# A change to a kernel

A Trainium2 kernel in raw Bass. Each change is traced through the code before it is run; then its result is given, and at the end why.

## The inputs

From the reference program:

~~~python
D_MODEL = 1024
BATCH = 1
SEQ = 512
DEPTH = 4
DEC_BATCH = 8
DEC_SEQ = 1
PAST_LEN = 1024
PAGE_SIZE = 128
N_MIXERS = 3
N_NSA = (DEPTH + 2) // 3
N_GDN = (DEPTH + 1) // 3
N_LRU = DEPTH // 3
NSA_DH = 64
NSA_HEADS = D_MODEL // NSA_DH
NSA_HPG = 4
NSA_KV = NSA_HEADS // NSA_HPG
NSA_Q = NSA_HEADS * NSA_DH
NSA_KVW = NSA_KV * NSA_DH
NSA_IN = NSA_Q + 6 * NSA_KVW + 3 * NSA_HEADS
ROT_DIM = NSA_DH // 4
ROPE_THETA = 500000.0
L_CMP = 32
L_SEL = 64
N_SEL = 16
WINDOW = 512
Q_BLOCK = 128
GDN_DK = 128
GDN_DV = 128
GDN_HEADS = D_MODEL // GDN_DV
GDN_QK = GDN_HEADS * GDN_DK
GDN_VW = GDN_HEADS * GDN_DV
GDN_CONV = 4
GDN_CONV_CH = 2 * GDN_QK + GDN_VW
GDN_IN = GDN_CONV_CH + GDN_VW + 2 * GDN_HEADS
GDN_CHUNK = 64
D_RNN = D_MODEL
LRU_BLOCKS = 8
LRU_BW = D_RNN // LRU_BLOCKS
LRU_CONV = 4
LRU_C = 8.0
D_FF = ((8 * D_MODEL // 3 + 127) // 128) * 128
FFN_CONV = 3
EPS = 1e-6
NEG = -1e30
FORCE = 1e4
kernel_name = 'nsa_gdn_rglru_hybrid_step'
~~~

The reference program's inputs, by name, type and shape:

~~~text
x_prompt: float32 [1, 512, 1024]
x_sample: float32 [8, 1, 1024]
cache_nsa_cmp: float32 [2, 80, 128, 2, 4, 64]
cache_nsa_sel: float32 [2, 80, 128, 2, 4, 64]
state_nsa_win: float32 [2, 8, 512, 2, 4, 64]
state_gdn_S: float32 [1, 8, 8, 128, 128]
state_gdn_conv: float32 [1, 8, 3, 3072]
state_lru_h: float32 [1, 8, 1024]
state_lru_conv: float32 [1, 8, 3, 1024]
state_ffn_conv: float32 [4, 8, 2, 5632]
page_table: int32 [8, 8]
norm_mix_g: float32 [4, 1024]
norm_ffn_g: float32 [4, 1024]
norm_final_g: float32 [1024]
nsa_w_in: float32 [2, 1024, 2608]
nsa_cmp_pe: float32 [2, 2, 32, 64]
nsa_cmp_w: float32 [2, 2, 32, 64, 64]
nsa_w_out: float32 [2, 1024, 1024]
gdn_w_in: float32 [1, 1024, 4112]
gdn_conv_w: float32 [1, 4, 3072]
gdn_A_log: float32 [1, 8]
gdn_dt_bias: float32 [1, 8]
gdn_norm_g: float32 [1, 128]
gdn_w_out: float32 [1, 1024, 1024]
lru_w_in: float32 [1, 1024, 2048]
lru_conv_w: float32 [1, 4, 1024]
lru_conv_b: float32 [1, 1024]
lru_w_ga: float32 [1, 8, 128, 128]
lru_b_ga: float32 [1, 1024]
lru_w_gx: float32 [1, 8, 128, 128]
lru_b_gx: float32 [1, 1024]
lru_lambda: float32 [1, 1024]
lru_w_out: float32 [1, 1024, 1024]
ffn_w_in: float32 [4, 1024, 5632]
ffn_conv_w: float32 [4, 3, 5632]
ffn_w_out: float32 [4, 2816, 1024]
~~~

## The kernel

This version passes the check below. Parts that the changes do not touch are left out, as marked.

~~~python
from contextlib import ExitStack
import concourse.bass as bass
from concourse import mybir
F32 = mybir.dt.float32
F32R = mybir.dt.float32r
BF16 = mybir.dt.bfloat16
I32 = mybir.dt.int32
ACT = mybir.ActivationFunctionType
ALU = mybir.AluOpType
AX = mybir.AxisListType.X
P = 128
D = 1024
KT = D // P
T = 512
B = 8
N = T + B
# ... lines 17 to 20 left out
FT = DFF // P
CH = 128
# ... lines 23 to 38 left out
        self.eng, self.sem, self.n, self.at = eng, sem, 0, 0
    def did(self, ins):
        ins.then_inc(self.sem, 1)
        self.n += 1
    def settle(self):
        self.eng.wait_ge(self.sem, self.at + self.n)
# ... lines 45 to 54 left out
    def sb(self, name, shape, dt=F32):
        return self.ctx.enter_context(self.nc.sbuf_tensor(f"{self.prefix}_{name}_sb", shape, dt))
# ... lines 57 to 60 left out
    def ps(self, name, shape, dt=F32):
        return self.ctx.enter_context(self.nc.psum_tensor(f"{self.prefix}_{name}", shape, dt))
    def sem(self, name):
        self.sems.append(self.nc.alloc_semaphore(f"{self.prefix}_{name}"))
        return self.sems[-1]
class Squares:
    def __init__(self, sc, g, ps, added):
        self.g, self.ps, self.added = g, ps, added
# ... lines 69 to 104 left out
    def __init__(self, sc, g, gain, parts=None):
# ... lines 106 to 133 left out
class Weights:
    def __init__(self, sc, cols, raws, slots, place=None):
        self.raws, self.slots, self.cols = raws, slots, cols
# ... lines 137 to 176 left out
    def project_first(self, pe, out, norm, projected):
        for kt in range(KT):
# ... lines 179 to 181 left out
            part = slice(kt * P, (kt + 1) * P)
# ... lines 183 to 187 left out
    def load(self, sp, u, src, cols=None, parts=None):
# ... lines 189 to 202 left out
    def project(self, pe, u, out, norm):
        pe.wait_ge(self.lo_done, u + 1)
        for kt in range(KT):
            part = slice(kt * P, (kt + 1) * P)
# ... lines 207 to 209 left out
def load_stage(nc, d, g):
    with ExitStack() as ctx:
        sc = Scope(nc, ctx, "load")
        other = sc.sb("other_half", [P, 2, P])
        ones = sc.sb("ones", [P, P])
        ps = sc.ps("ps", [P, 2, 512])
# ... lines 216 to 218 left out
        turned = sc.sem("turned")
        squares = Squares(sc, g, ps, lambda act, m: act.wait_ge(x_in[m // 2], 16))
        block = ctx.enter_context(nc.Block())
        @block.sync
        def _(sp):
            for c in range(4):
                sp.dma_start(g.xt[:, 2 * c:2 * c + 2], d["x_t"][:, 2 * c:2 * c + 2]).then_inc(x_in[c], 16)
            sp.dma_start(g.const[:], d["consts"]).then_inc(loaded, 16)
            sp.dma_start(g.norm_g[:], d["norm_g"]).then_inc(loaded, 16)
            for g2 in range(2):
                here, there = slice(64 * g2, 64 * g2 + 64), slice(64 - 64 * g2, P - 64 * g2)
                for k, name in enumerate(("ident", "causal")):
                    a = CONST_AT[name][0]
                    sp.dma_start(other[here, k, :], d["consts"][there, a:a + P]).then_inc(turned, 16)
            sp.wait_ge(loaded, 32)
        @block.tensor
        def _(pe):
            pe.wait_ge(made, 1)
            squares.pe(pe, ones[:, :], False)
            squares.pe(pe, ones[:, :], True)
        @block.scalar
        def _(act):
            act.wait_ge(made, 1)
            for m in range(KT):
                squares.act(act, m)
            squares.root(act)
        @block.vector
        def _(dve):
            dve.memset(g.eps[:], EPS)
            dve.memset(g.bias_one[:], 1.0)
            dve.memset(ones[:], 1.0).then_inc(made, 1)
            for m in range(1, KT - 1):
                squares.dve(dve, m)
            squares.invert(dve)
            dve.wait_ge(loaded, 32)
            dve.tensor_copy(g.ident16[:, 0, :], g.ident)
            dve.tensor_copy(g.causal16[:, 0, :], g.causal)
            dve.wait_ge(turned, 64)
            dve.tensor_copy(g.ident16[:, 1, :], other[:, 0, :])
            dve.tensor_copy(g.causal16[:, 1, :], other[:, 1, :])
def ffn_stage(nc, d, o, g, layer):
    groups = ((0, 12), (12, 10))
    with ExitStack() as ctx:
        sc = Scope(nc, ctx, f"ffn{layer}")
# ... lines 263 to 269 left out
        state = sc.sb("state", [P, FT * 2, 2, B])
# ... lines 271 to 274 left out
        ps = sc.ps("ps", [P, 2, 2, 2, 512])
# ... lines 276 to 281 left out
        zeroed = sc.sem("zeroed")
# ... lines 283 to 290 left out
        stored = sc.sem("stored")
# ... lines 292 to 296 left out
        block = ctx.enter_context(nc.Block())
# ... lines 298 to 303 left out
        def pairs(eng, gi, pair):
# ... lines 305 to 312 left out
        def _(sp):
            def w_in_load(f, gi):
                s = f[1] % 2
                if not starts(f):
                    sp.wait_ge(lo_done, at(f, 1, 8 * gi - 1))
                src = d["ffn_w_in"][layer, bass.ds(at(f, 1, 0), 1)].rearrange("o p n -> p (o n)")
                sp.dma_start(raw[:, s], src).then_inc(raw_in[s], 16)
            for gi, (f0, n) in enumerate(groups):
                if gi:
                    w_in_load((0, f0), gi)
                else:
                    for c in range(4):
                        sp.dma_start(piece(raw[:, 0], c), piece(d["ffn_w_in"][layer, 0], c)).then_inc(piece_in[c], 16)
                w_in_load((0, f0 + 1), gi)
                if gi == 0:
                    sp.dma_start(conv_w[:], d["ffn_conv_w"][layer]).then_inc(small_in, 16)
                    sp.dma_start(state[:], d["ffn_state"][layer]).then_inc(small_in, 16)
                with sp.Fori(1, n // 2) as i:
                    w_in_load((i, f0), gi), w_in_load((i, f0 + 1), gi)
                for m in range(KT):
                    sp.wait_ge(lo_done, f0 + n + 8 * gi + m - 1)
                    sp.dma_start(raw[:, m % 2, 0:n * P], d["ffn_w_out"][layer, m, :, f0 * P:(f0 + n) * P]).then_inc(raw_in[m % 2], 16)
            sp.wait_ge(joined, FT)
            sp.dma_start(o["ffn_last"][layer], last[:]).then_inc(stored, 16)
            sp.dma_start(o["ffn_old"][layer], state[:, :, 1, :]).then_inc(stored, 16)
            sp.wait_ge(stored, 32)
        @block.gpsimd
        def _(pool):
            pool.wait_ge(lo_done, 6)
            for b in range(2 * B // 4):
                at = 2 * B // 4 * layer + b
                pool.dma_start(o["win_kept"][at // B, at % B], d["win_state"][at // B, at % B]).then_inc(kept, 16)
            pool.wait_ge(kept, 16 * (2 * B // 4))
# ... lines 346 to 394 left out
        def _(act):
            def split(gi, s, size, f=None, c=None):
# ... lines 397 to 399 left out
                act.activation(w_hi[:, s, 0:size], raw[:, s, 0:size], ACT.Copy).then_inc(hi_done, 1)
# ... lines 401 to 446 left out
        def _(dve):
            own = Steps(dve, dve_own)
            def split(s, size, count):
                dve.wait_ge(hi_done, count)
                dve.tensor_tensor(w_lo[:, s, 0:size], raw[:, s, 0:size], w_hi[:, s, 0:size], ALU.subtract).then_inc(lo_done, 1)
            dve.memset(pre[:, :, :, 0:2], 0.0).then_inc(zeroed, 1)
# ... lines 453 to 459 left out
            dve.wait_ge(zeroed, 1)
            def taps(f, vg):
# ... lines 462 to 471 left out
                dve.scalar_tensor_tensor(y[:, T:N], old[0], w[0], y[:, T:N], ALU.mult, ALU.add).then_inc(convolved, 1)
            def join(f, f0):
# ... lines 474 to 482 left out
                dve.tensor_tensor(flat(inner_lo[:, k, :]), product[:, :], flat(inner_hi[:, k, :]), ALU.subtract).then_inc(joined, 1)
# ... lines 484 to 506 left out
class OutProjection:
    def __init__(self, sc, g, ps, w, first, hi, lo):
        self.g, self.ps, self.w, self.first = g, ps, w, first
# ... lines 510 to 518 left out
    def lead(self, act, y, kt):
        act.activation(self.hi[:, kt, :], y[:, kt, :], ACT.Copy).then_inc(self.hi_done, 1)
    def rest(self, dve, y, kt):
        dve.wait_ge(self.hi_done, kt + 1)
        dve.tensor_tensor(self.lo[:, kt, :], y[:, kt, :], self.hi[:, kt, :], ALU.subtract).then_inc(self.lo_done, 1)
    def tile(self, pe, m, kt):
# ... lines 525 to 528 left out
        slot, part = (self.first + m) % self.w.slots, slice(kt * P, (kt + 1) * P)
        mm = three_products(pe, lambda h: self.ps[:, 2 * (m % 3) + h, 0:H], self.w.hi[:, slot, part],
                            self.w.lo[:, slot, part], self.hi[:, kt], self.lo[:, kt], kt == 0, kt == KT - 1)
# ... lines 532 to 584 left out
def lru_stage(nc, d, o, g):
    with ExitStack() as ctx:
        sc = Scope(nc, ctx, "lru")
        small = sc.sb("small", [P, KT, 8])
        state = sc.sb("state", [P, KT, 3, B])
# ... lines 590 to 596 left out
        t2 = sc.sb("t", [P, 2, N])
# ... lines 598 to 605 left out
        ps = sc.ps("ps", [P, 8, 512])
# ... lines 607 to 611 left out
        zeroed = sc.sem("zeroed")
# ... lines 613 to 625 left out
        stored = sc.sem("stored")
        block = ctx.enter_context(nc.Block())
        @block.sync
        def _(sp):
            def w_src(u):
                return d["lru_w_in"][u // 2, :, u % 2 * KT * P:(u % 2 + 1) * KT * P]
            w_in.load_pieces(sp, w_src)
            for u in range(1, 2 * KT):
                if u > 1:
                    w_in.load(sp, u, w_src(u))
                if u == 1:
                    sp.dma_start(small[:], d["lru_small"]).then_inc(small_in, 16)
                    sp.dma_start(state[:], d["lru_state"]).then_inc(small_in, 16)
                    sp.dma_start(h0[:], d["lru_h0"]).then_inc(small_in, 16)
                    sp.dma_start(w_gates[:], d["lru_w_gates"]).then_inc(small_in, 16)
            proj.load(sp, d["lru_w_out"])
            sp.wait_ge(finished, KT)
            sp.dma_start(o["lru_last"], last[:]).then_inc(stored, 16)
            sp.dma_start(o["lru_h"], hs[:, :, T - 1:N]).then_inc(stored, 16)
            sp.dma_start(o["lru_old"], state[:, :, 1:3, :]).then_inc(stored, 16)
            sp.wait_ge(stored, 48)
        @block.tensor
        def _(pe):
            def gate_products(n):
                pe.wait_ge(convolved, n + 1)
                if n >= 1:
                    pe.wait_ge(activated, n)
                for w in range(2):
                    for h in range(2):
                        mm = pe.matmul(ps[:, 4 + 2 * w + h, 0:H], w_gates[:, w, n, :],
                                       xc[:, n % 3, h * H:(h + 1) * H], start=True, stop=True)
                mm.then_inc(gates_done, 1)
            w_in.project_first(pe, lambda u, h: ps[:, 2 * u + h, 0:H], norm, projected)
            pe.wait_ge(small_in, 64)
            for n in range(1, KT):
                for w in range(2):
                    pe.wait_ge(copied, 2 * (n - 1) + w + 1)
                    w_in.project(pe, 2 * n + w, lambda h: ps[:, 2 * w + h, 0:H], norm).then_inc(projected, 1)
                gate_products(n - 1)
            gate_products(KT - 1)
            pe.wait_ge(copied, 2 * KT)
            proj.pe(pe, then=lambda: pe.wait_ge(activated, KT))
        @block.scalar
        def _(act):
# ... lines 670 to 674 left out
            act.activation(rtmp[:, 1, :], rtmp[:, 0, :], ACT.Exp, scale=-1.0).then_inc(exp_done, 1)
            def halves(ap):
                return ap.rearrange("p (h n) -> p h n", h=2)
            def gates(n):
# ... lines 679 to 687 left out
                act.activation(a[:, s, :], r[:, s, :], ACT.Exp, scale=rate[:, 1, n:n + 1]).then_inc(activated, 1)
                act.wait_ge(activated, n + 1)
                act.activation(gelu[:, n % 3, :], raw[:, n % 3, :], ACT.Gelu_apprx_tanh).then_inc(gelued, 1)
                act.activation(root[:, s, :], t2[:, s, :], ACT.Sqrt).then_inc(rooted, 1)
            for n in range(KT):
# ... lines 693 to 703 left out
                act.activation(halves(raw[:, n % 3, :]), ps[:, 2:4, 0:H], ACT.Copy).then_inc(copied, 1)
# ... lines 705 to 715 left out
        def _(dve):
            own = Steps(dve, dve_own)
            dve.memset(pre[:, :, 0:3], 0.0).then_inc(zeroed, 1)
# ... lines 719 to 721 left out
            dve.wait_ge(zeroed, 1)
# ... lines 723 to 773 left out
GH = 8
GR = 40
def gdn_project(nc, d, o, g, v):
    with ExitStack() as ctx:
        sc = Scope(nc, ctx, "gdnp")
        w_ab = sc.sb("w_ab", [P, KT, GR])
        taps_w = sc.sb("taps", [P, GH, 3, 4])
        state = sc.sb("state", [P, GH, 3, 3, B])
# ... lines 782 to 790 left out
        ps = sc.ps("ps", [P, 8, 512])
# ... lines 792 to 795 left out
        zeroed = sc.sem("zeroed")
# ... lines 797 to 808 left out
        spread = sc.sem("spread")
        scaled = sc.sem("scaled")
        cum_done = sc.sem("cum_done")
        turned = sc.sem("turned")
        dve_own = sc.sem("dve_own")
        stored = sc.sem("stored")
        block = ctx.enter_context(nc.Block())
# ... lines 816 to 819 left out
        def _(sp):
            w.load_pieces(sp, w_src)
            sp.dma_start(w_ab[:], d["gdn_w_ab"]).then_inc(small_in, 16)
            sp.dma_start(heads_w[:], d["gdn_head_w"]).then_inc(small_in, 16)
            sp.dma_start(taps_w[:], d["gdn_taps"]).then_inc(small_in, 16)
            sp.dma_start(state[:], d["gdn_conv_state"]).then_inc(small_in, 16)
            sp.dma_start(v.norm_g[:], d["gdn_norm_g"]).then_inc(small_in, 16)
            for u in range(2, 4 * GH):
                w.load(sp, u, w_src(u))
            sp.wait_ge(convolved, 3 * GH)
            sp.dma_start(o["gdn_last"], last[:]).then_inc(stored, 16)
            sp.dma_start(o["gdn_old"], state[:, :, :, 1:3, :]).then_inc(stored, 16)
            sp.wait_ge(stored, 32)
        @block.tensor
        def _(pe):
# ... lines 835 to 841 left out
            def sums(h):
# ... lines 843 to 851 left out
            def spread_root(h, t):
# ... lines 853 to 857 left out
                mm.then_inc(spread, 1)
# ... lines 859 to 873 left out
            mm.then_inc(turned, 1)
            spread_root(GH - 1, 0), spread_root(GH - 1, 1)
        @block.scalar
        def _(act):
# ... lines 878 to 881 left out
            for h in range(GH):
                for t in range(3):
# ... lines 884 to 887 left out
                    else:
                        act.wait_ge(projected, 2)
                        lead(0)
                        act.wait_ge(zeroed, 1)
# ... lines 892 to 921 left out
                if h:
                    act.wait_ge(spread, 2 * h)
                act.activation(rs[:, :], ps[:, 6, 0:H], ACT.Sqrt, bias=g.eps[:, 0:1]).then_inc(rooted, 1)
                if h == 0:
                    act.wait_ge(abs_done, 1)
                    act.activation(decay[:, :], heads_w[:, 0:1], ACT.Exp)
                    act.activation(soft[:, 1, :], soft[:, 1, :], ACT.Exp, scale=-1.0).then_inc(exp_done, 1)
        @block.vector
        def _(dve):
            own = Steps(dve, dve_own)
            dve.memset(pre[:, :, 0:3], 0.0)
            dve.memset(v.rows[:, :], 0.0).then_inc(zeroed, 1)
# ... lines 934 to 940 left out
            dve.wait_ge(zeroed, 1)
            def taps(h, t):
# ... lines 943 to 950 left out
                dve.tensor_copy(last[:, h, t, :], x[:, T:T + 11]).then_inc(convolved, 1)
            def scale(h, t):
                dve.wait_ge(spread, 2 * h + t + 1)
# ... lines 954 to 961 left out
            def soften(h):
# ... lines 963 to 989 left out
                if h == 6:
# ... lines 991 to 993 left out
                    for c in range(NCH):
                        sl = slice(c * CH, (c + 1) * CH)
                        dve.tensor_tensor_scan(v.rows[0:GH, sl], soft[:, 2, 0:CH], soft[:, 0, sl], 0.0, ALU.mult, ALU.add)
                    dve.tensor_copy(v.rows[0:GH, T:N], soft[:, 0, T:N]).then_inc(cum_done, 1)
# ... lines 998 to 1016 left out
            dve.wait_ge(turned, 1)
            dve.tensor_copy(v.cum_tok[:, :, :], ps[:, 4, 0:NCH * GH].rearrange("p (c h) -> p c h", c=NCH))
HALF = CH // 2
def gdn_chunks(nc, d, o, g, v):
# ... lines 1021 to 1027 left out
    with ExitStack() as ctx:
        sc = Scope(nc, ctx, "gdnc")
# ... lines 1030 to 1033 left out
        packed = {n: sc.sb(f"{n}_packed", [P, HALF]) for n in ("ident", "strict_t", "same16", "pair16", "pair32")}
        state = sc.sb("state", [P, 2, 4, CH])
        ps = sc.ps("ps", [P, 2, 4, 4, CH])
# ... lines 1037 to 1040 left out
        stored = sc.sem("stored")
        block = ctx.enter_context(nc.Block())
# ... lines 1043 to 1054 left out
        def _(pe):
# ... lines 1056 to 1075 left out
            for c in range(NCH):
                cols = slice(c * CH, (c + 1) * CH)
# ... lines 1078 to 1154 left out
        def _(act):
            def run(x, out, src, func=ACT.Copy):
                act.activation(out, src, func).then_inc(act_did[x], 1)
            for c in range(NCH):
# ... lines 1159 to 1163 left out
                for x in range(2):
                    after(act, "dve", x, "decay", c)
                    run(x, buf["decay"][:, x], buf["decay"][:, x], ACT.Exp)
                for x in range(2):
                    after(act, "pe", x, "turn_l", c)
                    act.activation(buf["lower"][:, x, :, low], ps[:, x, 0, :, low], ACT.Copy)
# ... lines 1170 to 1176 left out
                for m in range(3):
                    for x in range(2):
                        after(act, "pe", x, f"pair{m}", c)
                        rows = low if m == 2 else slice(0, P)
                        run(x, buf["part"][rows, x], ps[rows, x, 2, :, low])
                        after(act, "pe", x, f"turn{m}", c)
                        run(x, buf["inv"][rows, x], ps[rows, x, 3, :, low])
# ... lines 1184 to 1193 left out
        def _(dve):
            def tt(x, out, a, b, op=ALU.mult):
                dve.tensor_tensor(out, a, b, op).then_inc(dve_did[x], 1)
            for name, t in packed.items():
# ... lines 1198 to 1200 left out
            dve.memset(state[:], 0.0).then_inc(cleared, 1)
            dve.wait_ge(cleared, 1)
            for c in range(NCH):
                for x in range(2):
                    after(dve, "pe", x, "spread_b", c)
                    tt(x, buf["k_beta"][:, x], chunk(v.k, x, c), ps[:, x, 2])
                    after(dve, "act", x, "exp_g", c)
                    for j in range(4):
                        at = v.cum_tok[:, c, 4 * x + j:4 * x + j + 1]
                        ins = dve.scalar_tensor_tensor(buf["decay"][:, x, j, :], ps[:, x, 0, j, :], at,
                                                       g.neg_upper, ALU.subtract, ALU.add)
# ... lines 1212 to 1223 left out
                for x in range(2):
                    after(dve, "dve", x, "power_t", c)
                    tt(x, buf["inv_t"][:, x], buf["power_t"][:, x], mask("ident"), ALU.add)
# ... lines 1227 to 1234 left out
                for e in range(3):
# ... lines 1236 to 1238 left out
                    for x in range(2):
                        if e == 0:
                            tt(x, buf["q_exp"][:, x], chunk(v.q, x, c), buf["exp_g"][:, x])
                        elif e == 1:
                            tt(x, buf["k_exp"][:, x], buf["k_beta"][:, x], buf["exp_g"][:, x])
                        else:
                            after(dve, "pe", x, "qk", c)
                            tt(x, buf["attn"][:, x], ps[:, x, 0], buf["decay"][:, x])
                for x in range(2):
                    after(dve, "pe", x, "join0", c)
                    tt(x, buf["inv_t"][:, x], buf["inv_t"][:, x], ps[:, x, 1, :, low], ALU.subtract)
                for x in range(2):
                    after(dve, "pe", x, "join1", c)
                    dve.tensor_tensor(buf["full_t"][high, x, :, high], buf["inv_t"][high, x], ps[high, x, 1, :, low], ALU.subtract)
                    tt(x, buf["full_t"][low, x, :, low], buf["inv_t"][low, x], ps[low, x, 1, :, low], ALU.subtract)
                for x in range(2):
                    after(dve, "pe", x, "join2", c)
                    dve.tensor_scalar(buf["full_t"][low, x, :, high], ps[low, x, 1, :, low], -1.0, None, ALU.mult).then_inc(dve_did[x], 1)
                for x in range(2):
                    after(dve, "act", x, "v_tok", c)
                    after(dve, "pe", x, "k_state", c)
                    tt(x, buf["rhs"][:, x], buf["rhs"][:, x], ps[:, x, 1], ALU.subtract)
                for x in range(2):
                    after(dve, "pe", x, "turn_k", c)
                    tt(x, buf["k_left"][:, x], ps[:, x, 0], wide(buf["decay"][:, x, :, CH - 1:CH]))
                for x in range(2):
                    after(dve, "pe", x, "out", c)
                    tt(x, state[:, x], state[:, x], wide(buf["exp_g"][:, x, :, CH - 1:CH]))
                for x in range(2):
                    after(dve, "pe", x, "update", c)
                    after(dve, "dve", x, "decay_s", c)
                    tt(x, state[:, x], state[:, x], ps[:, x, 1], ALU.add)
        @block.sync
        def _(sp):
            for x in range(2):
                after(sp, "dve", x, None, NCH)
            sp.dma_start(o["gdn_state_p"], state[:]).then_inc(stored, 16)
            sp.wait_ge(stored, 16)
SQ = 16
def gdn_samples(nc, d, o, g, v):
    with ExitStack() as ctx:
# ... lines 1280 to 1400 stand in the diff
        ps = sc.ps("ps", [P, 8, 512])
        w = Weights(sc, KT * P, 3, 3)
        y_hi, y_lo = [sc.sb(n, [P, KT, N], F32R) for n in ("y_hi", "y_lo")]
        proj = OutProjection(sc, g, ps, w, 0, y_hi, y_lo)
        sq = sc.sb("sq", [P, 3, N])
        to_row = sc.sb("to_row", [P, GH, GH])
        rows = sc.sb("rows", [P, N])
        made = sc.sem("made")
        squared = sc.sem("squared")
        summed = sc.sem("summed")
        rooted = sc.sem("rooted")
        inverted = sc.sem("inverted")
        spread = sc.sem("spread")
        scaled = sc.sem("scaled")
        dve_own = sc.sem("dve_own")
        block = ctx.enter_context(nc.Block())
        @block.sync
        def _(sp):
            proj.load(sp, d["gdn_w_out"])
        @block.tensor
        def _(pe):
            pe.wait_ge(made, 2)
            for h in range(GH):
                pe.wait_ge(squared, h + 1)
                for u in range(2):
                    mm = pe.matmul(ps[0:GH, u, 0:H], to_row[:, h, :], sq[:, h % 3, u * H:(u + 1) * H],
                                   start=(h == 0), stop=(h == GH - 1))
                mm.then_inc(summed, 1)
            pe.wait_ge(inverted, 1)
            for h in range(GH):
                if h >= 3:
                    pe.wait_ge(scaled, h - 2)
                for u in range(2):
                    mm = pe.matmul(ps[:, 2 + 2 * (h % 3) + u, 0:H], v.spread[:, h, :], rows[:, u * H:(u + 1) * H],
                                   start=True, stop=True)
                mm.then_inc(spread, 1)
            pe.wait_ge(scaled, GH - 1)
            proj.pe(pe, then=lambda: pe.wait_ge(scaled, GH))
        @block.scalar
        def _(act):
            for h in range(GH):
                if h >= 3:
                    act.wait_ge(summed, h - 2)
                act.activation(sq[:, h % 3, :], v.y[:, h, :], ACT.Square).then_inc(squared, 1)
            for u in range(2):
                w.lead(act, u)
            act.wait_ge(summed, GH)
            act.wait_ge(made, 2)
            act.activation(rows[0:GH, :].rearrange("p (h n) -> p h n", h=2), ps[0:GH, 0:2, 0:H], ACT.Sqrt,
                           bias=g.eps[0:GH, 0:1], scale=1.0 / P).then_inc(rooted, 1)
            w.lead(act, 2)
            for kt in range(GH):
                act.wait_ge(scaled, kt + 1)
                proj.lead(act, v.y, kt)
            proj.act(act)
        @block.vector
        def _(dve):
            own = Steps(dve, dve_own)
            flat_rows = to_row[:].rearrange("p a b -> p (a b)")
            dve.memset(rows[:, :], 0.0).then_inc(made, 1)
            own.did(dve.memset(flat_rows, 0.0))
            own.settle()
            dve.memset(flat_rows[:, 0:GH * GH:GH + 1], 1.0).then_inc(made, 1)
            w.rest(dve, 0), w.rest(dve, 1)
            dve.wait_ge(rooted, 1)
            dve.reciprocal(rows[0:GH, :], rows[0:GH, :]).then_inc(inverted, 1)
            for h in range(GH):
                dve.wait_ge(spread, h + 1)
                y = v.y[:, h, :]
                own.did(dve.scalar_tensor_tensor(halves(y), halves(y), v.norm_g[:, 0:1],
                                                 ps[:, 2 + 2 * (h % 3):4 + 2 * (h % 3), 0:H], ALU.mult, ALU.mult))
                own.settle()
                dve.tensor_tensor(y, y, v.gate[:, h, :], ALU.mult).then_inc(scaled, 1)
                if h:
                    proj.rest(dve, v.y, h - 1)
                if h == 2:
                    w.rest(dve, 2)
            proj.rest(dve, v.y, GH - 1)
            proj.dve(dve, rests=True)
def gdn_stage(nc, d, o, g):
    with ExitStack() as ctx:
        sc = Scope(nc, ctx, "gdn")
        v = Shared()
        v.q, v.k, v.v, v.gate = [sc.sb(n, [P, GH, N]) for n in ("q", "k", "v", "gate")]
        v.rows = sc.sb("rows", [P, N])
        v.cum_tok = sc.sb("cum_tok", [P, NCH, GH])
        v.spread = sc.sb("spread", [P, 2 * GH, P])
# ... lines 1488 to 1497 left out
VC = 280
def sample_queries(dve, out, q):
    for gp in range(2):
        rows = out[:, gp, :].rearrange("p (h x) -> p h x", h=2)[:, :, 0:P].rearrange("p h (l c) -> p h l c", c=32)
        for g2 in range(2):
            half = slice(64 * g2, 64 * g2 + 64)
            at = 8 * gp + 4 * g2
            ins = dve.tensor_copy(rows[half, :, :, at:at + 4],
                                  q[half, 4 * gp:4 * gp + 4, T:N].rearrange("p j (h l) -> p h l j", h=2))
# ... lines 1507 to 1519 left out
        at = (4 * h + l) * PAGES + 4 * c
        _, pages = nc.values_load_multi_w_load_instructions(v.table[0:1, at:at + 4], engines=(eng.engine,),
                                                            min_val=0, max_val=N_PHYS - 1)
# ... lines 1523 to 1526 left out
def nsa_base(nc, d, o, g, v, layer, j):
# ... lines 1528 to 1535 left out
    with ExitStack() as ctx:
        sc = Scope(nc, ctx, f"nsab{j}")
# ... lines 1538 to 1546 left out
        ps = sc.ps("ps", [P, 8, 512])
# ... lines 1548 to 1552 left out
        swap, part = g.square, g.rstd
# ... lines 1554 to 1578 left out
        zeroed = sc.sem("zeroed")
# ... lines 1580 to 1614 left out
        stored = sc.sem("stored")
        block = ctx.enter_context(nc.Block())
# ... lines 1617 to 1621 left out
        def _(sp):
# ... lines 1623 to 1645 left out
            for u in range(1, 22):
# ... lines 1647 to 1659 left out
                if u == 8:
                    sp.wait_ge(copied, 4)
                    sp.dma_start(o["nsa_kv"][j, :, 0:4], kv_c[:]).then_inc(stored, 16)
                if u == 12:
                    sp.wait_ge(rotated, 4)
                    sp.dma_start(o["nsa_kv"][j, :, 4:8], v.kv[:]).then_inc(v.stored, 16)
# ... lines 1666 to 1669 left out
            sp.dma_start(o["nsa_v"][j], v.vtn[:, 0:NCH]).then_inc(v.stored, 16)
            sp.dma_start(o["nsa_v_new"][j], v.vtn[0:B, NCH]).then_inc(v.stored, 16)
            sp.wait_ge(stored, 16)
        @block.tensor
        def _(pe):
            made = 0
            def compress_to(limit):
                nonlocal made
                for x in range(made, limit):
# ... lines 1679 to 1686 left out
                    cols = 64 if n else 40
                    for kv in range(2):
                        for g2 in range(2):
                            rows = slice(64 * g2, 64 * g2 + 64)
# ... lines 1691 to 1697 left out
            for u in range(2, 16):
# ... lines 1699 to 1701 left out
                for kt in range(KT):
                    cols = slice(kt * P, (kt + 1) * P)
# ... lines 1704 to 1711 left out
            def v_step(p, kt):
# ... lines 1713 to 1717 left out
                cols = slice(k * VC, (k + 1) * VC)
# ... lines 1719 to 1818 left out
        def _(act):
            w.lead_first(act, norm)
            def rope_swap(i, r):
# ... lines 1822 to 1824 left out
                else:
                    act.wait_ge(zeroed, 1)
# ... lines 1827 to 1858 left out
            def c_store(k):
                act.wait_ge(c_scored, k + 1)
                act.activation(c_turn[:, k, :], ps[:, 5, :], ACT.Copy).then_inc(c_stored, 1)
            def v_copies(p):
# ... lines 1863 to 1865 left out
                for tt in range(5):
                    rows = slice(0, P if tt < 4 else B)
# ... lines 1868 to 1885 left out
            act.activation(pc[:], pc[:], ACT.Exp).then_inc(c_exped, 1)
# ... lines 1887 to 1889 left out
            act.activation(v.cmp_v[:, :, :].rearrange("p a (g n) -> p a g n", g=2),
                           ps[0:PCMP, 7, 0:2 * P].rearrange("p (a g n) -> p a g n", a=2, g=2)[:, :, ::-1, :],
                           ACT.Copy).then_inc(cv_copied, 1)
            act.wait_ge(s_shifted, 1)
            act.activation(prob, prob, ACT.Exp, bias=nmax[:, 0:1], accum_out=total[:, 0:1]).then_inc(s_exped, 1)
            for m in range(2):
                act.wait_ge(c_turned, m + 1)
                act.activation(v.pct[:, 2 * m:2 * m + 2].rearrange("p i k n -> p (i k n)"), ps[:, 5, :],
                               ACT.Copy).then_inc(c_copied, 1)
                if m == 0:
                    act.wait_ge(s_turned, 1)
                    act.activation(prob_t[:, :, :].rearrange("p h n -> p (h n)"), ps[:, 6, 0:2 * P], ACT.Copy).then_inc(s_copied, 1)
            act.wait_ge(cv_turned, 2)
            act.activation(v_tok[:, :, :].rearrange("p h (a g n) -> p (h a) g n", a=2, g=2),
                           ps[:, 7, :].rearrange("p (h g n) -> p h g n", h=4, g=2)[:, :, ::-1, :], ACT.Copy).then_inc(cv_copied, 1)
# ... lines 1905 to 1908 left out
        def _(pool):
            for x in (x_hi, x_lo):
                ins = pool.memset(x[:, KT * N:].bitcast(F32), 0.0)
            ins.then_inc(padded, 1)
            pool.memset(swap_flat, 0.0).then_inc(zeroed, 1)
        @block.vector
        def _(dve):
# ... lines 1916 to 1932 left out
            def rotate(i, r):
# ... lines 1934 to 1937 left out
                dve.tensor_tensor(part[:, :], swap[:, r % 2, :], rope[:, 1, :], ALU.mult).then_inc(parted, 1)
# ... lines 1939 to 1941 left out
                dve.tensor_tensor(out, out, part[:, :], ALU.add).then_inc(rotated, 1)
# ... lines 1943 to 1956 left out
            rows = g.ident.rearrange("p (l h c) -> p l h c", h=2, c=16)
# ... lines 1958 to 1977 left out
            dve.tensor_tensor(pc[:], pc[:], spread16(stat[:, 0]), ALU.subtract).then_inc(c_shifted, 1)
# ... lines 1979 to 2007 left out
            dve.tensor_reduce(nmax[:, 0:1], prob, AX, ALU.max, negate=True).then_inc(s_shifted, 1)
# ... lines 2009 to 2021 left out
            dve.tensor_reduce(imp32, ps[:, 6, 256:256 + B * NCMP].rearrange("p (b c) -> p c b", b=B), AX, ALU.add).then_inc(s_summed, 1)
# ... lines 2023 to 2039 left out
def nsa_attend(nc, d, o, g, v, j):
# ... lines 2041 to 2043 left out
    with ExitStack() as ctx:
        sc = Scope(nc, ctx, f"nsat{j}")
# ... lines 2046 to 2063 left out
        ps = sc.ps("ps", [P, 8, 512])
# ... lines 2065 to 2070 left out
        turned = sc.sem("turned")
# ... lines 2072 to 2093 left out
        block = ctx.enter_context(nc.Block())
        def sample_rows(y):
            rows = ps[:, 7, 0:P].rearrange("p (l h a g j) -> p h g a j l", l=4, h=2, a=2, g=2)
# ... lines 2097 to 2102 left out
        def _(sp):
            for k in range(2, 12):
                sp.wait_ge(s_sliced, k - 1)
                sample_loads(nc, sp, d, v, j, k, range(2), kv_in)
                if k == 6:
                    for m in range(3):
                        w.load(sp, m, d["nsa_w_out"][j, m])
            for m in range(3, KT):
                w.load(sp, m, d["nsa_w_out"][j, m])
            sp.wait_ge(v.stored, 48)
        @block.gpsimd
        def _(pool):
            pool.memset(s_prob_t[:].rearrange("p t h n -> p (t h n)"), 0.0).then_inc(s_zeroed, 1)
            for k in range(2, 12):
                pool.wait_ge(s_sliced, k - 1)
                sample_loads(nc, pool, d, v, j, k, range(2, 4), kv_in_pool)
        @block.tensor
        def _(pe):
# ... lines 2121 to 2135 left out
            def turn(s):
                i, t = units[s // 2]
                pe.wait_ge(scaled, s + 1)
                for g2 in range(2):
# ... lines 2140 to 2143 left out
                    mm.then_inc(turned, 1)
# ... lines 2145 to 2218 left out
            def sample_join():
                pe.wait_ge(s_joined, 1)
                pe.transpose(ps[:, 7, 0:P], s_out[:, :], g.ident).then_inc(s_placed, 1)
# ... lines 2222 to 2253 left out
        def _(act):
            def exps(s):
                i, t = units[s // 2]
                act.wait_ge(maxed, s + 1)
                if s >= 4:
                    act.wait_ge(turned, 2 * (s - 3))
# ... lines 2260 to 2264 left out
            def copy_t(s, g2):
                i, t = units[s // 2]
                act.wait_ge(turned, 2 * s + g2 + 1)
                if s >= 4:
                    act.wait_ge(valued, s // 2 - 1)
                act.activation(prob_t[:, s % 4, g2, 0:(i + 1) * P], ps[:, 4 + g2, 0:(i + 1) * P],
                               ACT.Copy).then_inc(copied[g2], 1)
            def place(u):
                i, t = units[u]
                act.wait_ge(valued, u + 1)
                act.activation(v.y_hi[:, t, i * P:(i + 1) * P], ps[:, 6, 0:P],
                               ACT.Copy).then_inc(out_hi, 1)
# ... lines 2277 to 2289 left out
            def sample_new_copy():
                act.wait_ge(s_turned, 4)
                act.activation(s_new_t[:, :, :].rearrange("p b n -> p (b n)"), ps[0:B, 7, 0:2 * P],
                               ACT.Copy).then_inc(s_copied, 1)
# ... lines 2294 to 2323 left out
        def _(dve):
# ... lines 2325 to 2357 left out
            def rest(u):
                i, t = units[u]
                dve.wait_ge(out_hi, u + 1)
                cols = slice(i * P, (i + 1) * P)
# ... lines 2362 to 2434 left out
        self.ap, self.at = ap, 0
# ... lines 2436 to 2441 left out
        sc = Scope(nc, ctx, f"nsa{j}")
# ... lines 2443 to 2465 left out
        v.stored = sc.sem("stored")
# ... lines 2467 to 2469 left out
def final_stage(nc, d, o, g):
    with ExitStack() as ctx:
        sc = Scope(nc, ctx, "final")
        normed = sc.sem("normed")
        stored = sc.sem("stored")
        block = ctx.enter_context(nc.Block())
        @block.vector
        def _(dve):
            for kt in range(KT):
                dve.scalar_tensor_tensor(g.xn[:, kt, :], g.xt[:, kt, :], g.norm_g[:, 8, kt:kt + 1], g.rstd[:, :],
                                         ALU.mult, ALU.mult).then_inc(normed, 1)
        @block.sync
        def _(sp):
            for c in range(4):
                sp.wait_ge(normed, 2 * c + 2)
                sp.dma_start(o["y_t"][:, 2 * c:2 * c + 2], g.xn[:, 2 * c:2 * c + 2]).then_inc(stored, 16)
            sp.wait_ge(stored, 64)
# ... lines 2487 to 2499 left out
        sc = Scope(nc, ctx, "all")
# ... lines 2501 to 2512 left out
        g.ident, g.ones, g.neg_upper, g.strict_t, g.same16, g.pair16, g.pair32, g.pair64 = [
            const(g, n) for n in ("ident", "ones", "neg_upper", "strict_t", "same16", "pair16", "pair32", "pair64")]
# ... lines 2515 to 2574 left out
def lay_out(i):
# ... lines 2576 to 2616 left out
    cols = np.concatenate([order] + [kv0 + 256 * k + np.arange(256) for k in (0, 1, 2, 4)])
# ... lines 2618 to 2694 left out
~~~

## The check

Each version is built for the chip and then run in the instruction-level simulator with its race detector on. The run must end, and the outputs must be finite and agree with the reference within bounds. A version can fail by a data race, a semaphore race, a deadlock, NaN or inf, wrong values, a read of memory that it has not written, or a refusal by the build. The simulator fills memory that was never written with NaN and refuses most reads of bytes that still belong to an earlier tile.

## Change 1, to the kernel above

~~~diff
--- before.py
+++ after.py
@@ -1280,121 +1280,152 @@
         sc = Scope(nc, ctx, "gdns")
         pairs = GH * B
         state = sc.sb("state", [P, pairs, P])
-        kq = sc.sb("kq", [P, pairs, 2])
+        kq = sc.sb("kq", [P, 4, 2, SQ])
+        v_cols = sc.sb("v_cols", [P, 4, 2, SQ])
+        one_by_one = sc.sb("one_by_one", [P, 4, SQ, 32])
         qk = sc.sb("qk", [P, pairs])
-        eg, beta, u, t1, t2, dot = [sc.sb(n, [P, pairs]) for n in ("exp_g", "beta", "u", "t1", "t2", "dot")]
-        k_t = sc.sb("k_t", [P, P])
-        u_t = sc.sb("u_t", [pairs, P])
-        spread_u = sc.sb("spread_u", [P, 2, SQ, P])
+        sums = sc.sb("sums", [P, pairs])
+        eg = sc.sb("exp_g", [P, pairs])
+        beta = sc.sb("beta", [P, 4, 2, SQ])
+        beta_at = sc.sb("beta_at", [P, P])
+        beta_row = sc.sb("beta_row", [P, 1])
+        row_of = sc.sb("row_of", [P, SQ])
+        k_rows = sc.sb("k_rows", [P, P])
+        v_rows = sc.sb("v_rows", [P, P])
+        read_rows = sc.sb("read_rows", [P, P])
+        u_rows = sc.sb("u_rows", [P, P])
+        spread_u = sc.sb("spread_u", [P, SQ, P])
+        dot = sc.sb("dot", [P, pairs])
         ps = sc.ps("ps", [P, 8, 512])
-        zeroed = sc.sem("zeroed")
         states_in = [sc.sem(f"states_in{k}") for k in range(4)]
         packed = sc.sem("packed")
         spread = sc.sem("spread")
+        act_done = sc.sem("act_done")
+        turned = sc.sem("turned")
+        rows_done = sc.sem("rows_done")
+        decayed = sc.sem("decayed")
         read = sc.sem("read")
-        applied = sc.sem("applied")
-        act_done = sc.sem("act_done")
+        read_copied = sc.sem("read_copied")
         solved = sc.sem("solved")
-        turned = sc.sem("turned")
-        turned_copied = sc.sem("turned_copied")
         masked = sc.sem("masked")
         outer = sc.sem("outer")
         updated = sc.sem("updated")
+        turned_back = sc.sem("turned_back")
         dve_own = sc.sem("dve_own")
         stored = sc.sem("stored")
         block = ctx.enter_context(nc.Block())
         def cols(t):
             return t[:, :, T:N]
-        def by_head(t):
-            return t.rearrange("p (h b) -> p h b", b=B)
+        def by_strip(t):
+            return t.rearrange("p (s a) b -> p s a b", s=4)
+        def of_states(t, n):
+            return t.rearrange("p (s r) c -> p s r c", s=4)[:, :, 4 * n:4 * n + 4, :]
         @block.sync
         def _(sp):
-            for k in range(4):
-                sl = slice(k * SQ, (k + 1) * SQ)
-                sp.dma_start(state[:, sl], d["gdn_state"][:, sl]).then_inc(states_in[k], 16)
-            for k in range(4):
-                sp.wait_ge(updated, k + 1)
-                sp.dma_start(o["gdn_state_s"][:, k * SQ:(k + 1) * SQ, :], state[:, k * SQ:(k + 1) * SQ, :]).then_inc(stored, 16)
+            for s in range(4):
+                sl = slice(s * SQ, (s + 1) * SQ)
+                sp.dma_start(state[:, sl], d["gdn_state"][:, sl]).then_inc(states_in[s], 16)
+            for n in range(4):
+                sp.wait_ge(updated, n + 1)
+                sp.dma_start(of_states(o["gdn_state_s"], n), of_states(state[:], n)).then_inc(stored, 16)
             sp.wait_ge(stored, 64)
-        @block.gpsimd
-        def _(pool):
-            pool.memset(k_t[pairs:, :], 0.0)
-            pool.memset(spread_u[pairs:].rearrange("p a b c -> p (a b c)"), 0.0).then_inc(zeroed, 1)
         @block.tensor
         def _(pe):
             for h in range(GH):
-                pe.matmul(ps[:, 0, B * h:B * h + B], v.spread[:, h, :], v.rows[:, T:N], start=True, stop=True)
+                mm = pe.matmul(ps[:, 0, B * h:B * h + B], v.spread[:, h, :], v.rows[:, T:N], start=True, stop=True)
+            mm.then_inc(spread, 1)
             for h in range(GH):
                 mm = pe.matmul(ps[:, 1, B * h:B * h + B], v.spread[:, GH + h, :], v.rows[:, T:N], start=True, stop=True)
             mm.then_inc(spread, 1)
-            pe.wait_ge(packed, 2)
-            pe.matmul(ps[:, 2, 0:pairs], g.ones, qk[:, :], start=True, stop=True).then_inc(spread, 1)
-            pe.transpose(ps[0:pairs, 3, 0:P], kq[:, :, 0], g.ident).then_inc(turned, 1)
-            for i in range(pairs):
-                if i % SQ == 0:
-                    pe.wait_ge(states_in[i // SQ], 16)
-                mm = pe.matmul(ps[:, 4, 2 * i:2 * i + 2], state[:, i, :], kq[:, i, :], start=True, stop=True)
-            mm.then_inc(applied, 1)
-            pe.wait_ge(solved, 1)
-            pe.transpose(ps[0:pairs, 5, 0:P], u[:, :], g.ident).then_inc(turned, 1)
-            pe.wait_ge(zeroed, 1)
-            for k in range(4):
-                pe.wait_ge(masked, k + 1)
-                pe.wait_ge(turned_copied, 2)
-                if k:
-                    pe.wait_ge(updated, k)
-                for n in range(4):
-                    mm = pe.matmul(ps[:, n, :], k_t[:, :],
-                                   spread_u[:, k % 2, 4 * n:4 * n + 4, :].rearrange("p a c -> p (a c)"),
-                                   start=True, stop=True)
+            pe.wait_ge(packed, 1)
+            pe.transpose(ps[:, 2, 0:P], kq[:, :, :, :].rearrange("p s w r -> p (s w r)"), g.ident)
+            pe.transpose(ps[:, 2, P:2 * P], v_cols[:, :, :, :].rearrange("p s w r -> p (s w r)"), g.ident).then_inc(turned, 1)
+            pe.matmul(ps[:, 3, 0:pairs], g.ones, qk[:, :], start=True, stop=True).then_inc(spread, 1)
+            pe.wait_ge(decayed, 4)
+            for r in range(SQ):
+                for s in range(4):
+                    mm = pe.matmul(ps[32 * s:32 * s + 32, 4, 0:P], one_by_one[:, s, r, :], state[:, SQ * s + r, :],
+                                   start=(r == 0), stop=(r == SQ - 1))
+            mm.then_inc(read, 1)
+            for n in range(4):
+                pe.wait_ge(masked, n + 1)
+                if n == 0:
+                    pe.wait_ge(rows_done, 2)
+                if n == 1:
+                    pe.wait_ge(read_copied, 1)
+                if n >= 2:
+                    pe.wait_ge(updated, n - 1)
+                for s in range(4):
+                    rows = slice(32 * s, 32 * s + 32)
+                    mm = pe.matmul(ps[:, 4 * (n % 2) + s, :], k_rows[rows, :],
+                                   spread_u[rows, 4 * n:4 * n + 4, :].rearrange("p a c -> p (a c)"), start=True, stop=True)
                 mm.then_inc(outer, 1)
+            pe.wait_ge(updated, 3)
+            pe.transpose(ps[:, 0, 0:P], u_rows[:, :], g.ident)
+            pe.transpose(ps[:, 0, P:2 * P], read_rows[:, :], g.ident).then_inc(turned_back, 1)
         @block.scalar
         def _(act):
             act.wait_ge(spread, 1)
-            act.activation(eg[:, :], ps[:, 0, 0:pairs], ACT.Exp)
-            act.activation(beta[:, :], ps[:, 1, 0:pairs], ACT.Copy).then_inc(act_done, 1)
+            act.activation(eg[:, :], ps[:, 0, 0:pairs], ACT.Exp).then_inc(act_done, 1)
+            act.wait_ge(spread, 2)
+            act.wait_ge(packed, 1)
+            act.activation(beta[:, :, 0, :], ps[:, 1, 0:pairs].rearrange("p (s r) -> p s r", s=4), ACT.Copy).then_inc(act_done, 1)
             act.wait_ge(turned, 1)
-            act.activation(k_t[0:pairs, :], ps[0:pairs, 3, 0:P], ACT.Copy).then_inc(turned_copied, 1)
-            act.wait_ge(turned, 2)
-            act.activation(u_t[:, :], ps[0:pairs, 5, 0:P], ACT.Copy).then_inc(turned_copied, 1)
+            act.activation(k_rows[:, :], ps[:, 2, 0:P], ACT.Copy)
+            act.activation(v_rows[:, :], ps[:, 2, P:2 * P], ACT.Copy).then_inc(rows_done, 1)
+            act.wait_ge(spread, 3)
+            act.activation(sums[:, :], ps[:, 3, 0:pairs], ACT.Copy).then_inc(rows_done, 1)
+            act.wait_ge(read, 1)
+            act.activation(read_rows[:, :], ps[:, 4, 0:P], ACT.Copy).then_inc(read_copied, 1)
         @block.vector
         def _(dve):
             own = Steps(dve, dve_own)
-            dve.tensor_copy(kq[:, :, 0].rearrange("p (h b) -> p h b", b=B), cols(v.k))
-            dve.tensor_copy(kq[:, :, 1].rearrange("p (h b) -> p h b", b=B), cols(v.q)).then_inc(packed, 1)
-            dve.tensor_tensor(by_head(qk[:, :]), cols(v.k), cols(v.q), ALU.mult).then_inc(packed, 1)
-            dve.wait_ge(act_done, 1)
-            dve.wait_ge(spread, 2)
-            dve.wait_ge(applied, 1)
-            ks, qs = [ps[:, 4, 0:2 * pairs].rearrange("p (i w) -> p i w", w=2)[:, :, w] for w in range(2)]
-            own.did(dve.tensor_tensor(t1[:, :], ks, eg[:, :], ALU.mult))
-            own.did(dve.tensor_tensor(t2[:, :], qs, eg[:, :], ALU.mult))
+            flat_one = one_by_one[:, :, :, :].rearrange("p s r c -> p s (r c)")
+            own.did(dve.memset(beta[:, :, :, :].rearrange("p s w r -> p (s w r)"), 0.0))
+            own.did(dve.memset(v_cols[:, :, :, :].rearrange("p s w r -> p (s w r)"), 0.0))
+            own.did(dve.memset(one_by_one[:, :, :, :].rearrange("p s r c -> p (s r c)"), 0.0))
             own.settle()
-            own.did(dve.tensor_tensor(by_head(t1[:, :]), cols(v.v), by_head(t1[:, :]), ALU.subtract))
+            for w, t in enumerate((v.k, v.q)):
+                own.did(dve.tensor_copy(kq[:, :, w, :].rearrange("p s (a b) -> p s a b", b=B), by_strip(cols(t))))
+            own.did(dve.tensor_tensor(qk[:, :].rearrange("p (h b) -> p h b", b=B), cols(v.k), cols(v.q), ALU.mult))
             own.settle()
-            dve.tensor_tensor(u[:, :], t1[:, :], beta[:, :], ALU.mult).then_inc(solved, 1)
+            for w in range(2):
+                own.did(dve.tensor_copy(flat_one[:, :, 16 * w:16 * w + 33 * (SQ - 1) + 1:33], kq[:, :, w, :]))
+            own.did(dve.tensor_reduce(row_of[:, :], g.ident.rearrange("p (s w r) -> p w r s", w=2, r=SQ)[:, 0], AX, ALU.add))
+            own.settle()
+            dve.tensor_copy(v_cols[:, :, 0, :].rearrange("p s (a b) -> p s a b", b=B), by_strip(cols(v.v))).then_inc(packed, 1)
+            dve.wait_ge(act_done, 2)
+            own.did(dve.tensor_tensor(beta_at[:, :], g.ident, beta[:, :, :, :].rearrange("p s w r -> p (s w r)"), ALU.mult))
+            own.settle()
+            own.did(dve.tensor_reduce(beta_row[:, 0:1], beta_at[:, :], AX, ALU.add))
+            for s in range(4):
+                dve.wait_ge(states_in[s], 16)
+                part = state[:, s * SQ:(s + 1) * SQ, :]
+                dve.tensor_tensor(part, part, eg[:, s * SQ:(s + 1) * SQ].rearrange("p (i o) -> p i o", o=1)
+                                  .to_broadcast([P, SQ, P]), ALU.mult).then_inc(decayed, 1)
+            own.settle()
+            dve.wait_ge(rows_done, 2)
+            dve.wait_ge(read, 1)
+            dve.tensor_tensor(u_rows[:, :], v_rows[:, :], ps[:, 4, 0:P], ALU.subtract).then_inc(solved, 1)
             dve.wait_ge(solved, 1)
-            own.did(dve.tensor_tensor(dot[:, :], u[:, :], ps[:, 2, 0:pairs], ALU.mult))
+            dve.tensor_scalar(u_rows[:, :], u_rows[:, :], beta_row[:, 0:1], None, ALU.mult).then_inc(solved, 1)
+            dve.wait_ge(solved, 2)
+            for n in range(4):
+                at = slice(4 * n, 4 * n + 4)
+                dve.tensor_tensor(spread_u[:, at, :], u_rows[:, :].rearrange("p (o c) -> p o c", o=1).to_broadcast([P, 4, P]),
+                                  row_of[:, at].rearrange("p (i o) -> p i o", o=1).to_broadcast([P, 4, P]),
+                                  ALU.mult).then_inc(masked, 1)
+            for n in range(4):
+                dve.wait_ge(outer, n + 1)
+                part = of_states(state[:], n)
+                dve.tensor_tensor(part, part, ps[:, 4 * (n % 2):4 * (n % 2) + 4, :].rearrange("p s (r c) -> p s r c", c=P),
+                                  ALU.add).then_inc(updated, 1)
+            dve.wait_ge(turned_back, 1)
+            u_t, q_t = [ps[:, 0, at:at + P].rearrange("p (s w r) -> p w s r", w=2, r=SQ)[:, w] for w, at in ((0, 0), (1, P))]
+            own.did(dve.tensor_tensor(dot[:, :].rearrange("p (s r) -> p s r", s=4), u_t, sums[:, :].rearrange("p (s r) -> p s r", s=4), ALU.mult))
             own.settle()
-            own.did(dve.tensor_tensor(cols(v.y), by_head(dot[:, :]), by_head(t2[:, :]), ALU.add))
-            dve.wait_ge(turned_copied, 2)
-            def spread_rows(k):
-                if k >= 2:
-                    dve.wait_ge(outer, k - 1)
-                at = g.ident[0:pairs, k * SQ:(k + 1) * SQ].rearrange("p (i o) -> p i o", o=1).to_broadcast([pairs, SQ, P])
-                rows = u_t[:, :].rearrange("p (o c) -> p o c", o=1).to_broadcast([pairs, SQ, P])
-                dve.tensor_tensor(spread_u[0:pairs, k % 2], rows, at, ALU.mult).then_inc(masked, 1)
-            spread_rows(0)
-            for k in range(4):
-                if k < 3:
-                    spread_rows(k + 1)
-                part = state[:, k * SQ:(k + 1) * SQ, :]
-                own.did(dve.tensor_tensor(part, part, eg[:, k * SQ:(k + 1) * SQ].rearrange("p (i o) -> p i o", o=1)
-                                          .to_broadcast([P, SQ, P]), ALU.mult))
-                own.settle()
-                dve.wait_ge(outer, k + 1)
-                dve.tensor_tensor(part, part, ps[:, 0:4, :].rearrange("p a (b c) -> p (a b) c", c=P),
-                                  ALU.add).then_inc(updated, 1)
+            dve.tensor_tensor(by_strip(cols(v.y)), dot[:, :].rearrange("p (s a b) -> p s a b", s=4, b=B),
+                              q_t.rearrange("p s (a b) -> p s a b", b=B), ALU.add)
 def gdn_out(nc, d, o, g, v):
     with ExitStack() as ctx:
         sc = Scope(nc, ctx, "gdno")
~~~

### Trace

1. Hunk by hunk.
- Buffers: `kq` becomes [P,4,2,16]. `v_cols`, `one_by_one` [P,4,16,32], `sums`, `beta_at`, `beta_row`, `row_of`, `k_rows`, `v_rows`, `read_rows` and `u_rows` are new. `spread_u` becomes [P,16,P].
- Semaphores: `zeroed`, `applied` and `turned_copied` go. `rows_done`, `decayed`, `read_copied` and `turned_back` come.
- sync: stores `of_states(..., n)`, states 16s+4n..+3 for four s.
- gpsimd: removed, with the wait on `zeroed`.
- tensor: banks 0 to 3 for spreads, transposes and sums; bank 4 for the read; banks 4*(n%2)+s for the outer products; bank 0 for the final transposes.
- scalar: reads banks 0, 1, 2, 3 and 4.
- vector: packs, decays, solves from bank 4, masks, updates, and writes `v.y` from bank 0.

2. Does every new buffer get written before use? Both w of `kq` are copied. `v_cols` and `beta` are zeroed, then w=0 is filled. ACT writes `beta` after `packed` 1, which follows the settled memset. `one_by_one` is zeroed and settled before the diagonal copies. The removed pool memsets covered partitions 64 to 127 of `k_t` and `spread_u`; `k_rows` and `spread_u` are now written on all 128.

3. Is the diagonal slice in bounds? `16 * w:16 * w + 33 * (SQ - 1) + 1:33` for w=0 gives 0, 33, ..., 495. For w=1 it gives 16, ..., 511, the last element of 512. Each has 16 entries. Position 33r+16w is column r+16w of block r, so block r carries k in column r and q in column 16+r.

4. Read matmuls: r=0, s=0 to 3 start four groups in bank 4, on partitions 0, 32, 64 and 96; r=7 continues them and r=15 stops them. Can one start clear another group's bits? The Trainium skill's PSUM page limits the clear to bank × written quadrants, and each M=32 output fills exactly one quadrant, so the groups are independent. Start partition 96 is a legal column tile. `decayed` 4 covers every state slot, and it follows the `states_in` waits.

5. Meaning: row 32s+r is k·(decayed state) and row 32s+16+r is q·(decayed state). The old form multiplied by `eg` after the product; decaying first is equal. `beta_row` takes the diagonal of ident × beta: beta on k rows, zero on q rows. `u_rows` is therefore (v−kS)·beta on k rows and zero on q rows. `row_of[p, r]` is one only for w=0. With n=1, a=2, s=3, the outer product contracts partitions 96 to 127 and selects r=6, state 54; `of_states` picks the same one. The values agree.

6. Semaphore counts: `spread` reaches 1, 2, 3 in PE order. `act_done` reaches 2. `rows_done` reaches 1 after both row copies and 2 after `sums`. `decayed` reaches 4, `solved` 2, `masked` 4, `outer` 4 and `updated` 4. PE at n=0 needs `masked` 1, which needs `read` 1, already issued. n=2 waits for `updated` 1 and n=3 for 2. DVE's update n waits only for `outer` n+1. No cycle exists.

7. Same-engine vector hazards: `kq` and `qk` are settled before use. `beta_at` is settled before its reduce. `beta_row` is settled before the scale. `u_rows` is guarded by `solved` 1 and 2. The update's read of decayed `state` follows `outer`, which follows PE's wait for `decayed` 4. `dot` is settled before the last add.

8. Outer-product banks: n=0 writes banks 0 to 3 after `rows_done` 2, so ACT's reads of 0 to 3 are over. Row tile s always has its own bank. n=1 writes bank 4 after `read_copied` 1, and `masked` 2 implies DVE's bank 4 read ended. n=2 reuses 0 to 3 after `updated` 1. The final transposes reuse bank 0 after `updated` 3, which followed the n=2 read of bank 0. These close.

9. Who reads bank 4 after `read` becomes 1? ACT does:
`act.wait_ge(read, 1)` then `act.activation(read_rows[:, :], ps[:, 4, 0:P], ACT.Copy)`.
DVE does:
`dve.wait_ge(rows_done, 2)`, `dve.wait_ge(read, 1)`, then `dve.tensor_tensor(u_rows[:, :], v_rows[:, :], ps[:, 4, 0:P], ALU.subtract)`.
Both cover all four quadrants of the same bank. Is either ordered behind the other? `rows_done` 2 comes from the `sums` copy, which ACT issues before the read copy, so it orders nothing here. `read_copied` is awaited only by PE at n=1. `solved` is awaited only by DVE. ACT waits for no event of DVE after `packed`. The pair is therefore unordered, and one increment releases both.

10. Does read against read matter? The skill's PSUM page says any two different engines on one bank × quadrant at once raise `PSUM_COLLISION`, ScalarE read with VectorE read included, and that data can be wrong. The old code kept them apart: ACT read banks 0, 1, 3 and 5, and DVE read 4, 2 and 0 to 3, with banks 0, 1 and 3 separated by `act_done` and `turned_copied`. In `gdn_chunks`, the `decay` read of `ps[:, x, 0, j, :]` sits behind `after(dve, "act", x, "exp_g", c)` although the `decay` operands do not name `exp_g`. The `exp_g` source line is left out, so that is only a hint of the same care. Step 9 stands as an unguarded bank conflict, near certain in time because both engines are idle at that release unless `rows_done` or the decay work delays one; PE needs `decayed` 4 for `read`, so neither does.

11. Remaining places. Final `turned_back`: DVE alone reads bank 0. ACT's bank 1 read and DVE's work do not meet, since DVE reads no PSUM before `read`. Both DMA sides of `of_states` are [P,4,4,P], partition first, and the store follows `updated` n+1. SBUF grows by about 2 KiB per partition; the total cannot be formed from the printed lines.

12. Weighing: layout, counts and reuse close. The one place that does not is bank 4, where the `read_rows` copy and the `u_rows` subtract start on the same increment with no order between them. As plain bytes, two reads do not race, so a detector indifferent to read pairs would let this through; by the bank rule it is a conflict. The forecast is a PSUM bank conflict between ACT and DVE on bank 4, with real doubt left.

Verdict before the run: it fails with a data race (chance of passing: 45 in 100).

### Result

The version failed with a data race.

~~~text
PsumBankConflict: PSUM bank conflict (core 0): Activation READ(gdns_ps) and the earlier DVE READ(gdns_ps) both use PSUM bank 4, partitions 0-31, and nothing orders them: the earlier instruction is DVE instruction #1423 and engine Activation is only synchronized with DVE instructions through #1422.
Prior Instruction I-18420 : DVE TensorTensor wait:S[gdns_read]>=1 out=[dt.float32@gdns_u_rows_sb_set:[[128, 128], [1, 128]]] in=[dt.float32@gdns_v_rows_sb_set:[[128, 128], [1, 128]], dt.float32@gdns_ps_set+2048:[[4096, 128], [1, 128]]] op=AluOpType.subtract  update:S[gdns_solved]++1
Current Instruction I-18389 : ACT Activation wait:S[gdns_read]>=1 out=[dt.float32@gdns_read_rows_sb_set:[[128, 128], [1, 128]]] in=[dt.float32@gdns_ps_set+2048:[[4096, 128], [1, 128]], 0, 1, 0] func=ActivationFunctionType.Copy  update:S[gdns_read_copied]++1
~~~

## Trying a fix

Step 9 found it: DVE instruction #1423, the `u_rows` subtract, and the ACT copy into `read_rows` both read bank 4 on `gdns_read` >= 1 alone. ACT must wait for `solved` 1; this side leaves the DVE path to `masked` undelayed.

~~~diff
--- before.py
+++ after.py
@@ -1377,4 +1377,5 @@
             act.activation(sums[:, :], ps[:, 3, 0:pairs], ACT.Copy).then_inc(rows_done, 1)
             act.wait_ge(read, 1)
+            act.wait_ge(solved, 1)
             act.activation(read_rows[:, :], ps[:, 4, 0:P], ACT.Copy).then_inc(read_copied, 1)
         @block.vector
~~~

The subtract raises `solved` to 1 on completion, so the ACT read follows it. The second increment of `solved` is safe, since DVE issues it behind its own wait for 1. No cycle arises: the subtract needs `rows_done` 2, which ACT gives earlier, and `read`, which PE gives without `read_copied`. The run stopped at this conflict, so a fault in the updates, the final transposes or the values could still show, though their waits close on paper. Chance of passing: 88 in 100.

The patched version passed the check.

The pass confirms that the added wait closes the bank 4 conflict and hides no further fault that this check finds; the patched version was not run on a chip. The patch cures the fault and gives up only the overlap of the two reads. The cause's "on `gdns_read` >= 1 alone" is false for DVE, which also waits for `rows_done` 2. The kept wait on `read` is implied by `solved` 1. The printed code shows no other place to mend.

## Why change 1 failed

The deciding rule is in the message and in the Trainium skill's PSUM page: two different engines need an order between them on one bank and quadrant, reads against reads included.

Before the change, DVE alone read the product bank, bank 4; ACT read `k` and `u` from banks 3 and 5, and `turned_copied` kept those copies ahead of the reuse of banks 0 to 3.

A chip would be exposed too: the skill page measured `PSUM_COLLISION`, status 1004 and mostly wrong data for overlapping ScalarE and VectorE reads.

The trace in hindsight. The forecast was right. Step 9 decided it, and step 10 supplied the read-against-read rule.

Step 9's "ACT waits for no event of DVE after `packed`" holds only for direct waits: ACT's wait on `read` 1 follows PE's wait for `decayed` 4, so it is ordered behind DVE's decays. The subtract still stays unordered.

Step 10's "PE needs `decayed` 4 for `read`, so neither does" does not follow: no decay waits for `rows_done` 2, so `read` 1 does not imply that the `sums` copy has ended. How near in time the two reads start is not shown; the conflict rests on the missing order alone.

Step 12's doubt, a "detector indifferent to read pairs", is settled: the checker objects to two reads. Step 10's remark on `gdn_chunks` rested on left-out lines. The patched version's pass bears out the closing of counts and bank reuse in steps 6 and 8, as far as the check sees.

To carry over. When a change lets two different engines access the same PSUM bank and quadrant, reads against reads included, check that one access starts only after the other has completed, by a direct wait or through a chain of waits. A common increment that releases both orders neither.
